# A change to a kernel

A Trainium2 kernel in raw Bass. Each change is traced through the code before it is run; then its result is given, and at the end why.

## The inputs

From the reference program:

~~~python
D_MODEL = 2048
BATCH = 1
SEQ = 256
DEPTH = 1
DEC_BATCH = 8
DEC_SEQ = 4
PAST_LEN = 2048
PAGE_SIZE = 128
D_MIX = D_MODEL
D_MLSTM = D_MIX // 2
N_HEADS = 4
HEAD_DIM = D_MLSTM // N_HEADS
D_CONV = D_MIX - D_MLSTM
CONV_WIDTH = 31
D_FF = 5632
CHUNK = 64
EPS = 1e-6
FFN_RES = 0.5
D_IN = 4 * D_MLSTM + 2 * D_CONV + 2 * N_HEADS
kernel_name = "hymba_mlstm_conformerconv_macaron_step"
_drawn_inputs = setup_inputs
def setup_inputs(seed: int = 0) -> dict:
    key = jax.random.key(seed)
    ks = iter(jax.random.split(key, 40))
    nrm = lambda shape, s: jax.random.normal(next(ks), shape, jnp.float32) * s
    gain = lambda shape: 1.0 + nrm(shape, 0.05)
    Lr = DEPTH
    b_f = jnp.broadcast_to(jnp.linspace(3.0, 6.0, N_HEADS, dtype=jnp.float32), (Lr, N_HEADS)) + nrm((Lr, N_HEADS), 0.01)
    return {
        "x_prompt": nrm((BATCH, SEQ, D_MODEL), 1.0),
        "x_sample": nrm((DEC_BATCH, DEC_SEQ, D_MODEL), 1.0),
        "state_mlstm_C": nrm((Lr, DEC_BATCH, N_HEADS, HEAD_DIM, HEAD_DIM), 0.1),
        "state_mlstm_n": nrm((Lr, DEC_BATCH, N_HEADS, HEAD_DIM), 0.1),
        "state_mlstm_m": nrm((Lr, DEC_BATCH, N_HEADS), 1.0),
        "state_conv": nrm((Lr, DEC_BATCH, CONV_WIDTH - 1, D_CONV), 0.5),
        "g_ffn1_pre": gain((Lr, D_MODEL)),
        "w_ffn1_gate": nrm((Lr, D_MODEL, D_FF), D_MODEL ** -0.5),
        "w_ffn1_up": nrm((Lr, D_MODEL, D_FF), D_MODEL ** -0.5),
        "w_ffn1_down": nrm((Lr, D_FF, D_MODEL), D_FF ** -0.5),
        "g_ffn1_post": gain((Lr, D_MODEL)),
        "g_mix_pre": gain((Lr, D_MODEL)),
        "w_in": nrm((Lr, D_MODEL, D_IN), D_MODEL ** -0.5),
        "b_igate": nrm((Lr, N_HEADS), 0.1),
        "b_fgate": b_f,
        "w_dw": nrm((Lr, CONV_WIDTH, D_CONV), CONV_WIDTH ** -0.5),
        "b_dw": nrm((Lr, D_CONV), 0.02),
        "g_conv_ln": gain((Lr, D_CONV)),
        "b_conv_ln": nrm((Lr, D_CONV), 0.02),
        "w_out": nrm((Lr, D_MIX, D_MODEL), D_MIX ** -0.5),
        "g_mix_post": gain((Lr, D_MODEL)),
        "g_ffn2_pre": gain((Lr, D_MODEL)),
        "w_ffn2_gate": nrm((Lr, D_MODEL, D_FF), D_MODEL ** -0.5),
        "w_ffn2_up": nrm((Lr, D_MODEL, D_FF), D_MODEL ** -0.5),
        "w_ffn2_down": nrm((Lr, D_FF, D_MODEL), D_FF ** -0.5),
        "g_ffn2_post": gain((Lr, D_MODEL)),
    }
def setup_inputs(seed=0):
    import zlib
    import numpy as np
    out = dict(_drawn_inputs(seed))
    spreads = {}
    factors = {'b_dw': 3.473, 'b_conv_ln': 7.614, 'g_ffn2_post': 3.455}
    for name, (base, spread) in spreads.items():
        noise = np.random.default_rng([zlib.crc32(name.encode()), seed]).standard_normal(out[name].shape)
        drawn = base * np.exp(spread * noise) if base else spread * noise
        out[name] = __import__('jax').numpy.asarray(drawn.astype(out[name].dtype))
    for name, factor in factors.items():
        out[name] = (out[name] * factor).astype(out[name].dtype)
    return out
~~~

## The kernel

This version passes the check below. Parts that the changes do not touch are left out, as marked.

~~~python
from contextlib import ExitStack
import concourse.bass as bass
import concourse.mybir as mybir
import numpy as np
F32 = mybir.dt.float32
F32R = mybir.dt.float32r
ALU = mybir.AluOpType
ACT = mybir.ActivationFunctionType
AX_X = mybir.AxisListType.X
P = 128
D_MODEL = 2048
D_FF = 5632
SEQ = 256
NB, NT = 8, 4
NS = NB * NT
TOK = SEQ + NS
H, DH = 4, 256
DC = DH // P
D_MLSTM = H * DH
D_CONV = D_MODEL - D_MLSTM
TAPS = 31
# ... lines 22 to 25 left out
CH = 8
# ... lines 27 to 35 left out
NEXT_SPLITS = {4: 5, 5: 8, 6: 10, 7: 12, 8: 14, 9: 15}
NEXT_LOW = {4: 7, 5: 9, 6: 11, 7: 13, 8: 15, 9: 16, 10: 16, 11: 16}
# ... lines 38 to 43 stand in the diff
DOWN_PIECES = [XC * n // CH for n in FF_HALVES]
FFN_PIECES = sum(UP_PIECES) + sum(DOWN_PIECES)
# ... lines 46 to 48 left out
OUT_P, OUT_T = EARLY_P + H * HEAD_TILES * XC // CH, EARLY_T + H * HEAD_TILES
# ... lines 50 to 57 left out
R_BM, R_EM, R_WI, R_GK, ROWS = 0, TOK, 2 * TOK, 2 * TOK + NS, 3 * TOK + NS
# ... lines 59 to 68 left out
GATE_M = 32
TAP_PAIRS = (4, 3, 3, 4)
TAPS_FROM = (13, 10, 10, 10)
LATE = (2, 0, 0, 3)
# ... lines 73 to 76 left out
Q_GROUP = 4
# ... lines 78 to 80 left out
        for n, kind in enumerate(("a0", "b0", "a1", "b1")):
            if (h, kind) != EARLY:
                kinds[CONV_AT[h] // 2 + n] = (h, kind)
        for n, kind in enumerate(("k0", "k1", "v0", "v1", "q0", "q1")):
            kinds[KEYS_AT[h] // 2 + n] = (h, kind)
        for n, kind in enumerate(("o0", "o1")):
            kinds[GATE_O_AT[h] // 2 + n] = (h, kind)
    return kinds
TILE_KINDS = tile_kinds()
def tile_of(h, kind):
    return EARLY_T if (h, kind) == EARLY else HEAD_T + TILE_KINDS.index((h, kind))
# ... lines 92 to 107 left out
        self.eng, self.sem, self.base, self.k, self.i, self.per = eng, sem, 0, 0, None, 0
# ... lines 109 to 117 left out
def hybrid_layer_kernel(nc, stream, x_in, vecs, gate_w, gate_vec, c_in, n_in, conv_in,
                        y_out, cp_out, np_out, cs_out, ns_out, m_out, conv_out):
    with ExitStack() as ctx:
        def sb(name, shape, dt=F32):
            return ctx.enter_context(nc.sbuf_tensor(name, shape, dt))
        def sem(name):
            return ctx.enter_context(nc.semaphore(name))
# ... lines 125 to 131 left out
        ident = sb("ident", [P, P])
# ... lines 133 to 141 left out
        scr = sb("scr", [P, 7, TOK])
        arena = [-(-nc.sbuf_base // 32) * 32]
        pad_bytes = -(-4 * PADT // 32) * 32
        def place(name, shape, dt=F32, where=None):
            t = nc.alloc_sbuf_tensor_at(name, shape, dt, offset=where if where is not None else arena[0])
            if where is None:
                arena[0] += -(-4 * int(np.prod(shape[1:])) // 32) * 32
            return t
# ... lines 150 to 156 stand in the diff
        y_at = arena[0]
        y = place("y", [P, XC, TOK])
# ... lines 159 to 163 left out
        qkvo = place("qkvo", [P, 4, DC, TOK])
        yc = place("yc", [P, CC, TOK])
        c_at = arena[0]
        C = place("C", [P, NB, DC, DH])
# ... lines 168 to 172 left out
        cpr = place("cpr", [P, DC, DH])
        bc = place("bc", [P, 2, ROWS])
        vtok = place("vtok", [P, 2, DH])
        k4 = place("k4", [P, DH], F32R)
        v4 = place("v4", [P, DH], F32R)
        vs = place("vs", [P, DH])
# ... lines 179 to 186 left out
        gwt_at = vm_at + 4 * 5 * TOK
# ... lines 188 to 194 stand in the diff
        prod_at = arena[0]
        prod = place("prod", [P, NT, NB, TAPS])
# ... lines 197 to 212 left out
        gv = place("gv", [H, 2 + NB])
# ... lines 214 to 219 stand in the diff
        kv4 = cpr[:, :, :].rearrange("p c e -> p (c e)").rearrange("p (a c m) -> p a c m", a=2, c=DC)
        psum = ctx.enter_context(nc.psum_tensor("bank", [P, 8, 512], F32))
        bank = [psum[:, i, :] for i in range(8)]
# ... lines 223 to 235 left out
        tile_evicted = sem("tile_evicted")
# ... lines 237 to 250 left out
        rows_stored, bc_landed = sem("rows_stored"), [sem(f"bc_landed{n}") for n in range(2)]
# ... lines 252 to 256 left out
        tr_done, dec_hi, dec_lo, vm_ready, tr_evicted = (sem("tr_done"), sem("dec_hi"), sem("dec_lo"),
                                                         sem("vm_ready"), sem("tr_evicted"))
        kv4_ready = sem("kv4_ready")
# ... lines 260 to 262 left out
        sc_done, st_ready, num_done, rden_ready, ro_ready = (sem("sc_done"), sem("st_ready"), sem("num_done"),
                                                             sem("rden_ready"), sem("ro_ready"))
        osig_ready, hm_ready, hm_hi, mix_ready, kg_ready = (
            sem("osig_ready"), sem("hm_ready"), sem("hm_hi"), sem("mix_ready"), sem("kg_ready"))
# ... lines 267 to 275 left out
                                                  sem("x_second"))
# ... lines 277 to 285 stand in the diff
            return vec[:, k:k + 1]
# ... lines 287 to 299 left out
        def conv_a(h, j):
            return scr[:, j if h == 0 else 0, :]
        def conv_b(h, j):
            return scr[:, 5 + j if h == 0 else 1, :]
# ... lines 304 to 362 left out
        def _(pe):
# ... lines 364 to 377 left out
            def project(T, g, tper, gper, i, between=None):
                tile_start(T, tper, i)
                for n in range(XC // CH):
                    piece_start(g + n, gper, i)
                    for j in range(CH):
                        k = n * CH + j
                        last = multiply(T, g + n, j, k, xh, xl, k == 0, k == XC - 1)
# ... lines 385 to 388 left out
            def project_first(T, g, x_from):
# ... lines 390 to 412 left out
                for k in range(1, XC):
# ... lines 414 to 430 left out
                    for t, n, j in blocks:
                        last = pe.matmul(out[t], whi[:, w[t], cols[t]], xl[:, k, :], start=False, stop=k == XC - 1)
                        if j == CH - 1:
                            last.then_inc(piece_done, 1)
            def keep_warm(n, out=bank[0]):
                for _ in range(n):
                    pe.matmul(out[:, 0:P], ones[:, :], ones[:, :], start=True, stop=True)
            def feature_sums():
                pe.matmul(bank[4][:, 0:TOK], ones[:, :], y[:, 0, :], start=True, stop=True).then_inc(norm_sum, 1)
            def token_sums(src, first, last, rest=0):
                for c, lo in enumerate(BLOCKS):
                    if rest and c == 1:
                        pe.wait_ge(sq_rest, rest)
                    mm = pe.matmul(bank[4][:, c:c + 1], src[:, lo:lo + P], ones[:, 0:1],
                                   start=first and c == 0, stop=last, skip_group_check=True)
                if last:
                    mm.then_inc(norm_sum, 1)
            def post_norm(stage, banks):
# ... lines 449 to 451 left out
                token_sums(sq[:, 1, :], False, True, stage + 1)
# ... lines 453 to 459 stand in the diff
                        mm = pe.transpose(bank[b][:, lo:lo + P], nfac[:, c:c + 1].broadcast_to([P, P]), ident[:, :])
                    mm.then_inc(norm_row, 1)
            def down(T, g, tiles, n_chunks, tper, gper, i, h_from, half):
                for f in range(tiles * n_chunks):
# ... lines 464 to 470 left out
                    last = multiply(T + t, g + f // CH, f % CH, k, hh, hl, k == 0 and not (kept and half),
                                    k == n_chunks - 1 and not (kept and half == 0), LAST_BANK if kept else None)
                    if f % CH == CH - 1:
                        last.then_inc(piece_done, 1)
            def ffn(g, T, h_from, x_from, sums):
                for half, n in enumerate(FF_HALVES):
# ... lines 477 to 506 left out
            def gate_parts():
# ... lines 508 to 511 left out
                for r in range(XC // Q_GROUP):
                    for j in range(Q_GROUP):
                        mm = pe.matmul(bank[7][GATE_M * j:GATE_M * (j + 1), 0:TOK], gwt[:, r * Q_GROUP + j, :],
                                       x[:, r * Q_GROUP + j, :], start=r == 0, stop=r == XC // Q_GROUP - 1,
                                       skip_group_check=True, tile_position=(0, GATE_M * j))
                mm.then_inc(gates_part, 1)
            def gate_sums():
                pe.wait_ge(sel_ready, 2)
                pe.wait_ge(gates_kept, 1)
                pe.matmul(bank[7][0:NS + H, 0:TOK], sel[:, :], scr[:, 4, :], start=True, stop=True).then_inc(gates_done, 1)
            def token_columns():
                pe.wait_ge(args_ready, 1)
                pe.wait_ge(rows_ready, 5)
                pe.wait_ge(tile_evicted, tile_of(0, "k1") + 1)
                turn8 = ident[0:NS + H, 0:2 * NS].rearrange("p (a m) -> p a m", m=NS)[:, :, 0:H]
                for t in range(3):
                    mm = pe.matmul(bank[7][:, 2 * H * t:2 * H * (t + 1)], both[:, t * P:(t + 1) * P], turn8,
                                   start=True, stop=True)
                mm.then_inc(colT_done, 1)
            def to_token_major(h):
                pe.wait_ge(kv4_ready, h + 1)
# ... lines 533 to 535 left out
                for j, src in enumerate((2, 1)):
                    for c in range(DC):
# ... lines 538 to 550 stand in the diff
                k, q = qkvo[:, 1, :, :], qkvo[:, 0, :, :]
                for lo, n, s, l in ((0, SEQ, 0, 0), (SEQ, P, P, P)):
# ... lines 553 to 555 left out
                for c in range(DC):
                    mm = pe.matmul(bank[7][:, SEQ + P:SEQ + P + NS], kv4[:, 0, c, :], q[:, c, SEQ:TOK],
                                   start=(c == 0), stop=(c == DC - 1))
                mm.then_inc(sc_done, 1)
            def query_memory(h):
# ... lines 561 to 565 left out
                for r in range(NB // Q_GROUP):
                    for c in range(DC):
                        for j in range(Q_GROUP):
                            mm = pe.matmul(bank[4][NS * j:NS * (j + 1), 0:DH], qw[:, c, r, :],
# ... lines 570 to 572 left out
                mm.then_inc(qc_done, 1)
            def denominators(h):
                pe.wait_ge(st_ready, h + 1)
                pe.wait_ge(sums_ready, h + 1)
                out = bank[7]
                pe.matmul(out[:, 0:P], ones[:, :], st[:, 0:P], start=True, stop=False, skip_group_check=True)
# ... lines 579 to 587 stand in the diff
                    pe.matmul(out[:, 0:SEQ], vtok[:, 0, cols], st[:, 0:SEQ], start=True, stop=False,
                              skip_group_check=True)
                    pe.matmul(out[:, P:SEQ], vtok[:, 1, cols], st[:, SEQ:SEQ + P], start=False, stop=True,
                              skip_group_check=True)
                    pe.matmul(out[:, SEQ:TOK], qct[:, cols], st[:, SEQ + P:SEQ + P + NS], start=False, stop=True,
                              skip_group_check=True).then_inc(num_done, 1)
            def update_memory(h, b):
# ... lines 595 to 599 left out
                out = bank[4 if b % 2 else 7]
                for c in range(DC):
# ... lines 602 to 628 stand in the diff
                pe.matmul(bank[4][:, 0:TOK], ones[:, :], ysum[:, :], start=True, stop=True).then_inc(ln_sum, 1)
            def ln_squares():
# ... lines 631 to 660 left out
            for p in range(MIX_FROM, MIX):
# ... lines 662 to 667 left out
                for j in range(CH):
                    k = p % 2 * CH + j
                    last = multiply(T, g, j, k, xh, xl, k == 0, k == XC - 1)
# ... lines 671 to 681 left out
            for n in range(4 * early):
# ... lines 683 to 689 left out
                last = multiply(OUT_T + q, OUT_P + p, j, k, mh, ml, k == 0, False)
                if j == CH - 1:
                    last.then_inc(piece_done, 1)
                between(MIX + p, j)
            for n in range(4 * CC):
# ... lines 695 to 700 left out
                last = multiply_conv(OUT_T + q, OUT_P + 3 + p, j, k, False)
                if j == CH - 1:
                    last.then_inc(piece_done, 1)
                between(MIX + 3 + p, j)
            piece_start(OUT_P + 7, 0, None)
            pe.wait_ge(mix_ready, 2 * H)
            for q in range(4):
                for n in range(DC):
                    last = multiply(OUT_T + q, OUT_P + 7, DC * q + n, early + n, mh, ml, False, n == DC - 1)
                if q < 3:
                    last.then_inc(out0_done, 1)
            last.then_inc(piece_done, 1)
            def out_half(T, g, lo, i):
                piece_start(g, 8, i)
                for j in range(CH):
                    if lo:
                        last = multiply_conv(T, g, j, j, j == CH - 1)
                    else:
                        last = multiply(T, g, j, j, mh, ml, j == 0, False)
                last.then_inc(piece_done, 1)
# ... lines 721 to 726 left out
            post_norm(1, (4, 5))
# ... lines 728 to 740 stand in the diff
                if g >= PIECES:
# ... lines 742 to 745 left out
                act.activation(whi[:, g % SLOTS, :], raw[:, g % SLOTS, :], ACT.Copy).then_inc(hi_ready, 1)
            def load_table(k, func):
                act.activation(warm[:, k:k + 1], ones[:, 0:1], func)
            def pre_root(k):
                act.wait_ge(norm_sum, k + 1)
                act.activation(scr[:, 6, :], bank[4][:, 0:TOK], ACT.Sqrt, scale=1.0 / D_MODEL, bias=eps[:, 0:1])\
# ... lines 752 to 756 left out
            def early_operands(pre, post):
                act.activation(scr[:, 0, :], x[:, 0, :], ACT.Copy, scale=gain(pre, 0)).then_inc(old_first, 1)
                act.activation(y[:, 1, :], y[:, 1, :], ACT.Copy, scale=gain(post, 1)).then_inc(y_second, 1)
            def x_operands(g, pre, stage, splits):
                n_new, n_x = (XC - 2) * stage, XC * (stage + 1)
                act.wait_ge(norm_row, 2 * stage + 2)
                act.activation(rpost[:, :], bank[5][:, 0:TOK], ACT.Copy).then_inc(rpost_ready, 1)
                for c in range(1, XC):
# ... lines 765 to 767 left out
                    if c == 1:
                        act.wait_ge(x_ready, n_x + 1)
                        act.activation(x[:, 0, :], bank[6][:, 0:TOK], ACT.Copy).then_inc(x_first, 1)
# ... lines 771 to 774 left out
                    act.activation(xh[:, c, :], x[:, c, :], ACT.Copy, scale=gain(pre, c)).then_inc(x_hi, 1)
# ... lines 776 to 779 left out
            def first_operands():
# ... lines 781 to 799 left out
                act.activation(whi[:, 1, HALF:PIECE], raw[:, 1, HALF:PIECE], ACT.Copy).then_inc(hi_ready, 1)
# ... lines 801 to 809 left out
            def ffn(g, T, f_from, sq_from, norm_at):
                for half, n in enumerate(FF_HALVES):
                    def gate_up(i, T, f, k, before, after):
                        for p in before:
                            split_hi(p, 8, i)
                        act.wait_ge(tile_evicted, at(T + 1, 4, i))
                        if i is not None or f >= 1:
                            act.wait_ge(gated, at(f, 2, i))
                        act.activation(scr[:, 2, :], scr[:, f % 2, :], ACT.Sigmoid).then_inc(sig_ready, 1)
# ... lines 819 to 821 left out
                        act.activation(hh[:, k, :], scr[:, 4, :], ACT.Copy).then_inc(h_hi, 1)
# ... lines 823 to 835 left out
                            gate_up(i, T + 2 * jj, f_from + jj, i * 2 + jj, (g4 + 3, g4 + 4), (g4 + 5, g4 + 6))
# ... lines 837 to 843 stand in the diff
                    if half == 0:
# ... lines 845 to 851 left out
            def last_squares(src):
                act.activation(sq[:, 1, 0:P], src[:, 0:P], ACT.Square).then_inc(sq_ready, 1)
                act.activation(sq[:, 1, P:TOK], src[:, P:TOK], ACT.Square).then_inc(sq_rest, 1)
            def down_body(g, T, tiles, n, per, i, half, sq_from, d0, norm_at):
                t = 0
                for p in range(per):
                    split_hi(g + p + LOOK, per, i)
                    if (p + 1) * CH >= (t + 1) * n:
                        if half == 1:
# ... lines 861 to 865 left out
                            if c < XC - 1:
                                act.wait_ge(tile_evicted, T + t + 1)
                                src = y[:, c, :]
                            else:
                                act.wait_ge(piece_done, g + per)
                                src = bank[LAST_BANK][:, 0:TOK]
                            act.wait_ge(ssq_added, SQ_BUFS + sq_from + c - 1)
                            if c < XC - 1:
                                act.activation(sq[:, c % 2, :], src, ACT.Square).then_inc(sq_ready, 1)
# ... lines 875 to 896 left out
            def gate_rows():
# ... lines 898 to 906 left out
                act.dma_start(row_copy[:, 0:R_GK], rows[:, :]).then_inc(rows_stored, 16)
                act.dma_start(row_copy[:, R_GK:ROWS], rowg[:, 0:TOK]).then_inc(rows_stored, 16)
            def conv_part(h, c):
                if h == 0 and c == 9:
                    act.wait_ge(tile_evicted, tile_of(0, "b1") + 1)
                    act.activation(scr[:, 2:4, :], scr[:, 5:7, :], ACT.Sigmoid).then_inc(sigb_ready, 2)
                if h and c in (4, 8):
                    j = int(c > 4)
                    act.wait_ge(tile_evicted, tile_of(h, f"b{j}") + 1)
                    act.wait_ge(u_ready, 2 * h + j)
                    act.activation(scr[:, 2, :], scr[:, 1, :], ACT.Sigmoid).then_inc(sigb_ready, 1)
# ... lines 918 to 920 left out
                    act.dma_start(upad[:, :, DEC_AT:UP_W], conv_in[h]).then_inc(hist_landed, 16)
# ... lines 922 to 927 stand in the diff
                if k == 6 and h:
# ... lines 929 to 934 left out
                if h == 0 and k == 6:
                    act.wait_ge(rows_stored, 32)
                    spread_rows(0)
                    spread_rows(1)
                if k == 9:
# ... lines 940 to 945 left out
                    act.activation(wt[:, 0:SEQ], bc[:, h % 2, R_BM:R_BM + SEQ], ACT.Exp, bias=col[:, 0, h:h + 1])
                    act.activation(wt[:, SEQ:SEQ + P], bc[:, h % 2, R_BM + P:R_BM + SEQ], ACT.Exp, bias=col[:, 2, h:h + 1])
# ... lines 948 to 950 left out
                if k == 8:
                    act.wait_ge(tile_evicted, tile_of(h, "v1") + 1)
                    for n in range(2):
                        last = act.activation(kv4[:, n, :, :].rearrange("p c (j t) -> p c j t", j=P // NS),
# ... lines 955 to 961 stand in the diff
                    if h:
                        act.wait_ge(qc_evicted, h)
# ... lines 964 to 980 stand in the diff
                    for b in range(4 * (k - 12), 4 * (k - 11)):
                        act.activation(vm[:, b, :], v4[:, :].bitcast(F32), ACT.Copy, scale=mask[:, b:b + 1])\
# ... lines 983 to 986 left out
            def gate_part(h, o):
                if o in (2, 4):
                    e = o // 2 - 1
                    act.wait_ge(tile_evicted, tile_of(h, f"o{e}") + 1)
# ... lines 991 to 994 left out
                    act.activation(qkvo[:, 3, e, :], scr[:, 3, :], ACT.Sigmoid).then_inc(osig_ready, 1)
                if o in ((7, 7) if h == H - 1 else (5, 7)):
                    for e in (0, 1) if h == H - 1 else ((o - 5) // 2,):
                        act.wait_ge(hm_ready, 2 * h + e + 1)
                        act.activation(mh[:, h * DC + e, :], bank[5 + e][:, 0:TOK], ACT.Copy).then_inc(hm_hi, 1)
            def ln_part(p):
                if p == MIX - 6:
# ... lines 1002 to 1007 left out
                    act.activation(scr[:, 0, :], yc[:, 7, :], ACT.Square).then_inc(ln_sq, 1)
                if p == MIX - 3:
                    act.wait_ge(ln_var, 1)
                    act.activation(scr[:, 2, :], scr[:, 1, :], ACT.Sqrt).then_inc(ln_sd, 1)
# ... lines 1012 to 1043 left out
            def out_squares(t, first, i):
                act.wait_ge(tile_evicted, at(OUT_T + t + 1, 4, i))
                act.wait_ge(ssq_added, at(SQ_BUFS + XC - 1 + t - 1, 4, i))
                if first:
                    act.wait_ge(mix_ready, 2 * H)
# ... lines 1049 to 1062 left out
            last = bank[(OUT_T + XC - 1) % 4][:, 0:TOK]
# ... lines 1064 to 1066 left out
            last_squares(last)
            act.activation(y[:, XC - 1, :], last, ACT.Copy).then_inc(tile_evicted, 1)
# ... lines 1069 to 1097 stand in the diff
            link = chain.link
            def split_lo(g, per=0, i=None):
# ... lines 1100 to 1104 left out
            def pre_factor(k):
                dve.wait_ge(norm_sd, k + 1)
                dve.reciprocal(rstd[:, :], scr[:, 6, :]).then_inc(rstd_ready, 1)
# ... lines 1108 to 1198 left out
            def evict_scaled(T, tper, i, out, k=None):
                src = bank[tile_bank(T)][:, 0:TOK]
# ... lines 1201 to 1244 left out
            def down_body(g, T, tiles, n, per, i, half, d0):
                t = 0
                for p in range(per):
                    split_lo(g + p + LOOK, per, i)
                    if (p + 1) * CH >= (t + 1) * n:
                        t += 1
                        if d0 + t == XC:
                            if half == 0:
                                dve.memset(mark[:, :], 0.0).then_inc(tile_evicted, 1)
# ... lines 1254 to 1256 left out
                        src = bank[(T + t - 1) % 4][:, 0:TOK]
                        if half == 0:
                            ins = dve.tensor_copy(out, src)
                        else:
                            ins = dve.tensor_tensor(out, src, out, ALU.add)
                        ins.then_inc(tile_evicted, 1)
            def evict(p):
                h, kind = TILE_KINDS[p // 2 - 1]
                T = HEAD_T + p // 2 - 1
                j = int(kind[1])
                src = bank[tile_bank(T)][:, 0:TOK]
                dve.wait_ge(piece_done, HEAD_P + p)
                if kind[0] == "a":
                    if h:
                        dve.wait_ge(u_ready, 2 if (h, j) == (1, 1) else 2 * h + j)
                    ins = dve.tensor_tensor(conv_a(h, j), src, rstd[:, :], ALU.mult)
                elif kind[0] == "b":
                    if h:
                        dve.wait_ge(sigb_ready, 2 * h + j)
                    ins = dve.tensor_tensor(conv_b(h, j), src, rstd[:, :], ALU.mult)
                elif kind[0] == "k":
# ... lines 1278 to 1283 stand in the diff
                else:
                    if 2 * h + j:
                        dve.wait_ge(osig_ready, 2 * h + j)
                    ins = dve.tensor_tensor(scr[:, 3, :], src, rstd[:, :], ALU.mult)
                ins.then_inc(tile_evicted, 1)
# ... lines 1289 to 1317 left out
            for k in range(2):
                last = dve.tensor_scalar(padded(igp, k), compact(raw_i, k), gv[:, 0:1], None, ALU.add)
# ... lines 1320 to 1325 left out
            for row in (lfm, lfb):
                for k in range(2):
                    last = dve.scalar_tensor_tensor(out=padded(row, k), in0=compact(g_f, k), scalar=0.0,
                                                    in1=compact(log_f, k), op0=ALU.min, op1=ALU.subtract)
            link(last)
            dve.wait_ge(tile_evicted, EARLY_T + 1)
# ... lines 1332 to 1354 left out
            def tap(h, j, k):
# ... lines 1356 to 1362 left out
                else:
                    dve.wait_ge(tap_chain, n - 1)
                    ins = dve.scalar_tensor_tensor(out=out, in0=up_prompt(j, SEQ, k), scalar=w, in1=acc,
# ... lines 1366 to 1371 stand in the diff
                        dve.wait_ge(red_ready, n)
                    windows = bass.AP(upad, j * UP_W + DEC_AT, [[2 * UP_W, P], [1, NT], [DEC_W, NB], [1, TAPS]])
                    taps = bass.AP(vec, V_TAP + n * TAPS, [[VEC, P], [0, NT], [0, NB], [1, TAPS]])
                    dve.tensor_tensor(prod[:, :, :, :], windows, taps, ALU.mult).then_inc(prod_ready, 1)
                    dve.wait_ge(prod_ready, n + 1)
                    y_dec = yc[:, n, SEQ:TOK].rearrange("p (b t) -> p t b", t=NT)
                    dve.tensor_reduce(y_dec, prod[:, :, :, :], AX_X, ALU.add).then_inc(red_ready, 1)
# ... lines 1379 to 1397 left out
            def head_part(h, k):
                late = LATE[h] > 0
                if k == 7 and h == 0:
                    dve.wait_ge(colT_done, 1)
# ... lines 1402 to 1407 stand in the diff
                        dve.scalar_tensor_tensor(out=v4[r:r + NS, :], in0=bank[7][r:r + NS, 0:DH],
# ... lines 1409 to 1411 left out
                    dve.tensor_tensor(k4[half, :], bank[7][half, DH:2 * DH], k4[half, :].bitcast(F32), ALU.subtract)\
                       .then_inc(dec_lo, 1)
                if k == 12:
                    dve.wait_ge(tile_evicted, tile_of(h, "q1") + 1)
                    dve.wait_ge(bc_landed[h % 2], 16 * (h // 2 + 1))
                    if h:
                        dve.wait_ge(num_done, 3 * h)
                    n, groups = Q_GROUP * NT, NB // Q_GROUP
                    w = bc[:, h % 2, R_WI:R_GK].rearrange("p (r i) -> p r i", r=groups).unsqueeze(1)
                    link(dve.tensor_tensor(bass.AP(qw, 0, [[DC * groups * NS, P], [groups * NS, DC], [NS + n, groups], [1, n]]),
                                           qkvo[:, 0, :, SEQ:TOK].rearrange("p c (r i) -> p c r i", r=groups),
                                           w.broadcast_to([P, DC, groups, n]), ALU.mult))
                    for r in range(groups):
                        old = n0[:, h, :, Q_GROUP * r:Q_GROUP * (r + 1)].unsqueeze(3).broadcast_to([P, DC, Q_GROUP, NT])
                        last = dve.tensor_tensor(qwn[:, :, n * r:n * (r + 1)].rearrange("p c (b t) -> p c b t", t=NT),
                                                 qw[:, :, r, n * r:n * (r + 1)].rearrange("p c (b t) -> p c b t", t=NT),
                                                 old, ALU.mult)
                    link(last)
                    dve.tensor_tensor(qwn[:, 0, :], qwn[:, 0, :], qwn[:, 1, :], ALU.add).then_inc(qw_ready, 1)
                if k == 13:
                    dve.wait_ge(sc_done, h + 1)
                    dve.wait_ge(w_ready, h + 1)
                    if h:
                        dve.wait_ge(num_done, 3 * h)
# ... lines 1436 to 1442 stand in the diff
                                      again[:, P:P + NS].rearrange("p (r j t) -> p r j t", j=Q_GROUP, t=NT),
                                      own, ALU.add).then_inc(st_ready, 1)
                    dve.tensor_tensor(scr[:, 4, P:SEQ], again[:, 0:P], st[:, P:SEQ], ALU.add)
                    dve.tensor_tensor(scr[:, 4, SEQ:TOK], again[:, P:P + NS], qwn[:, 0, :], ALU.add)\
                       .then_inc(sums_ready, 1)
                if k == (16 if late else 15):
                    dve.wait_ge(qc_done, h + 1)
                    dve.wait_ge(turn_ready, 2)
                    dve.scalar_tensor_tensor(out=qct[:, :], in0=bank[4][:, 0:DH], scalar=turn[:, 0:1], in1=vs[:, :],
# ... lines 1452 to 1454 left out
                if k == 14 and not late:
                    new_normaliser(h)
                if k == 15:
                    dve.wait_ge(num_done, 3 * h + 1)
                    den = bank[7][:, 0:TOK]
                    link(dve.scalar_tensor_tensor(out=scr[:, 4, :], in0=den, scalar=-1.0,
                                                  in1=bc[:, h % 2, R_EM:R_EM + TOK], op0=ALU.mult, op1=ALU.max))
                    dve.tensor_tensor(scr[:, 4, :], den, scr[:, 4, :], ALU.max).then_inc(den_ready, 1)
                    dve.wait_ge(den_ready, h + 1)
                    dve.reciprocal(scr[:, 4, :], scr[:, 4, :]).then_inc(rden_ready, 1)
                first = k - 16 - LATE[h]
                for b in ((0, 1, 2), (3, 4), (5, 6, 7))[first] if 0 <= first < 3 else ():
                    dve.wait_ge(cu_done, NB * h + b + 1)
                    src = bank[4 if b % 2 else 7][:, :]
# ... lines 1469 to 1474 left out
            def new_normaliser(h):
                dve.wait_ge(kg_ready, h + 1)
# ... lines 1477 to 1483 left out
            def gate_part(h, o):
                late = h == H - 1
# ... lines 1486 to 1496 left out
            def ln_part(p):
# ... lines 1498 to 1511 left out
                if p == MIX - 3:
                    dve.wait_ge(ln_sqsum, 1)
                    dve.wait_ge(sigb_ready, 2 * H)
                    dve.tensor_scalar(scr[:, 1, :], mean, 1.0 / D_CONV, EPS, ALU.mult, ALU.add).then_inc(ln_var, 1)
# ... lines 1516 to 1534 left out
            for p in range(MIX_FROM, MIX + 8):
# ... lines 1536 to 1543 left out
                if p >= MIX:
                    ln_part(p)
# ... lines 1546 to 1558 stand in the diff
                    if p >= 4:
                        dve.wait_ge(piece_done, at(OUT_P + p + 1, 8, i))
# ... lines 1561 to 1575 left out
        def _(pool):
# ... lines 1577 to 1676 left out
            for n, (cm, step) in enumerate(((1, 0), (-1, 1))):
                for r in range(NB // Q_GROUP):
                    for lo, hi, at0 in ((0, 3, NS), (3, 4, 12 - (NS + NT) * 3)):
                        last = pool.affine_select(out=turns[:, r, lo:hi, :], in_=turns[:, r, lo:hi, :],
# ... lines 1681 to 1683 left out
                last.then_inc(cap_ready if n else pool_chain, 1)
# ... lines 1685 to 1688 left out
            def conv_part(h, c):
                for j in ((0, 1) if c == 11 else ()) if h == 0 else {7 if h == 1 else 5: (0,), 9: (1,)}.get(c, ()):
# ... lines 1691 to 1695 left out
                    a, sig = qkvo[:, 3, 0, :] if (h, f"a{j}") == EARLY else conv_a(h, j), conv_sig(h, j)
# ... lines 1697 to 1705 left out
            def head_part(h, k):
                if k == 8:
# ... lines 1708 to 1711 left out
                    pool.tensor_tensor(wt[:, SEQ + P:SEQ + P + NS], bc[:, h % 2, R_BM + SEQ:R_BM + TOK], cap[:, :], ALU.add)\
                        .then_inc(cap_added, 1)
# ... lines 1714 to 1720 stand in the diff
                if k == 10:
                    pool.wait_ge(w_exp, h + 1)
# ... lines 1723 to 1725 left out
            def gate_part(h, o):
                if o in (3, 5):
# ... lines 1728 to 1730 left out
                    pool.tensor_tensor(qkvo[:, 3, e, :], qkvo[:, 3, e, :], scr[:, 4, :], ALU.mult).then_inc(ro_ready, 1)
# ... lines 1732 to 1767 left out
def _pieces(w, order):
    chunks = w.reshape(w.shape[0] // P, P, w.shape[1] // P, P)
    flat = np.array(order).reshape(-1, CH, 2)
# ... lines 1771 to 1786 left out
def kernel(**inputs):
# ... lines 1788 to 1799 left out
    late = [(q, k) for q in range(4) for k in range(DC * (H - 1), CH)]
# ... lines 1801 to 1843 left out
~~~

## The check

Each version is built for the chip and then run in the instruction-level simulator with its race detector on. The run must end, and the outputs must be finite and agree with the reference within bounds. A version can fail by a data race, a semaphore race, a deadlock, NaN or inf, wrong values, a read of memory that it has not written, or a refusal by the build. The simulator fills memory that was never written with NaN and refuses most reads of bytes that still belong to an earlier tile.

## Change 1, to the kernel above

~~~diff
--- before.py
+++ after.py
@@ -38,6 +38,7 @@
 LAST_GROUPS = ((0, 2), (2, 4), (4, 6), (6, 8), (8, 10), (10, 11))
 LAST_POOL = ((11, 12), (12, 14), (14, 16))
 LAST_BANK = 5
+LATE_BANK = (7, 6, 5, 7)
 BLOCKS = (0, P, TOK - P)
 FIRST = 5
 UP_PIECES = [2 * n * XC // CH for n in FF_HALVES]
@@ -150,7 +151,8 @@
         xl_at = arena[0]
         xl = place("xl", [P, XC, TOK], F32R)
         row_copy = nc.dram_tensor("row_copy", [H, ROWS], F32, kind="Internal").ap()
-        late = nc.dram_tensor("late", [H, P, 4, DH], F32, kind="Internal").ap()
+        turned_v = nc.dram_tensor("turned_v", [H, SEQ // NS, NS, DC, P // NS, NS], F32, kind="Internal").ap()
+        turned_k = nc.dram_tensor("turned_k", [H, SEQ // NS, NS, DC, P // NS, NS], F32, kind="Internal").ap()
         mix_at = arena[0]
         hh = place("hh", [P, FF_HALVES[0], TOK], F32R)
         hl = place("hl", [P, FF_HALVES[0], TOK], F32R)
@@ -188,7 +190,7 @@
         gwt = place("gwt", [P, XC, GATE_M], F32, gwt_at)
         assert gwt_at + 4 * XC * GATE_M <= vm_at + 4 * NB * DH
         vm = place("vm", [P, NB, DH], F32R)
-        late_kv = place("late_kv", [P, H, 4, DH], F32, xl_at)
+        late_kv = place("late_kv", [P, 2, 2 * H, DH], F32, xl_at)
         late_c = place("late_c", [P, H, DC, DH], F32, vm_at)
         upad_at = arena[0]
         upad = place("upad", [P, 2, UP_W])
@@ -214,6 +216,12 @@
         mout = place("mout", [H, 1 + NB])
         assert arena[0] <= nc.sbuf_usable_end, (arena, nc.sbuf_usable_end)
         rowc, rowg = both[0:H, :], both[NS:NS + H, :]
+        def squares(h):
+            flat = prod[:, :, :, :].rearrange("p t b k -> p (t b k)") if h < H - 1 else bc[:, 0, :]
+            return flat[:, 0:DC * SEQ].rearrange("p (c s) -> p c s", c=DC)
+        key_squares = qkvo[:, 2, :, :].rearrange("p c t -> p (c t)")[:, 0:DC * SEQ].rearrange("p (c s) -> p c s", c=DC)
+        def by_token(a, h):
+            return a[h].rearrange("j b c i a -> (j b) (c i a)").rearrange("(t p) e -> p t e", p=P)
         ysum = rpost
         own = bass.AP(ident, 0, [[P, P], [Q_GROUP * NT, NB // Q_GROUP], [NS + NT, Q_GROUP], [1, NT]])
         qct = sq[:, :, :].rearrange("p a t -> p (a t)")[:, 0:DH]
@@ -277,9 +285,9 @@
         nn_ready = sem("nn_ready")
         cap_ready, cap_added = sem("cap_ready"), sem("cap_added")
         turn_ready, sums_ready = sem("turn_ready"), sem("sums_ready")
-        late_stored, late_landed = sem("late_stored"), sem("late_landed")
+        v_turned, v_stored, v_landed = sem("v_turned"), sem("v_stored"), sem("v_landed")
+        k_turned, k_stored, late_landed = sem("k_turned"), sem("k_stored"), sem("late_landed")
         late_done, late_copied = sem("late_done"), sem("late_copied")
-        turned, late_turned = sem("turned"), sem("late_turned")
         block = ctx.enter_context(nc.Block())
         def gain(name, c):
             k = GAINS.index(name) * XC + c
@@ -453,7 +461,7 @@
                 if stage < 2:
                     keep_warm(2)
                 else:
-                    key_turns(0)
+                    keep_warm(1)
                 pe.wait_ge(norm_fac, stage + 1)
                 for b in banks:
                     for c, lo in enumerate(BLOCKS):
@@ -538,13 +546,6 @@
                         mm = pe.transpose(bank[7][:, (2 * j + c) * P:(2 * j + c + 1) * P],
                                           kv4[:, src - 1, c, :], ident[:, :])
                 mm.then_inc(tr_done, 1)
-                if h:
-                    pe.wait_ge(mix_ready, 2 * h)
-                for t in range(2):
-                    for c in range(DC):
-                        mm = pe.transpose(bank[5][:, (2 * t + c) * P:(2 * t + c + 1) * P],
-                                          qkvo[:, 2, c, t * P:(t + 1) * P], ident[:, :])
-                mm.then_inc(tr_done, 1)
             def scores(h):
                 pe.wait_ge(tile_evicted, tile_of(h, "q1") + 1)
                 pe.wait_ge(dec_lo, h + 1)
@@ -579,9 +580,11 @@
                 pe.matmul(out[:, P:TOK], ones[:, :], scr[:, 4, P:TOK], start=False, stop=True, skip_group_check=True)\
                     .then_inc(num_done, 1)
             def attend(h):
-                pe.wait_ge(tr_evicted, h + 1)
+                pe.wait_ge(v_landed, 16 * (h + 1))
                 pe.wait_ge(sums_ready, h + 1)
                 pe.wait_ge(qc_evicted, h + 1)
+                if h:
+                    pe.wait_ge(mix_ready, 2 * h)
                 for e in range(DC):
                     out = bank[5 + e]
                     cols = slice(e * P, (e + 1) * P)
@@ -602,27 +605,17 @@
                     mm = pe.matmul(out[:, c * DH:(c + 1) * DH], k4[:, c * P:(c + 1) * P], vm[:, b, :],
                                    start=True, stop=True)
                 mm.then_inc(cu_done, 1)
-            def key_turns(h):
-                if h == 0:
-                    pe.wait_ge(late_landed, 16)
-                else:
-                    pe.wait_ge(late_turned, h)
-                for t in range(2):
-                    for c in range(DC):
-                        mm = pe.transpose(bank[6][:, (2 * t + c) * P:(2 * t + c + 1) * P],
-                                          late_kv[:, h, 2 + c, t * P:(t + 1) * P], ident[:, :])
-                mm.then_inc(turned, 1)
             def prompt_memory(h):
-                pe.wait_ge(late_turned, h + 1)
-                if h == 0:
+                pe.wait_ge(late_landed, 32)
+                if h == 2:
                     pe.wait_ge(rpost_ready, 3)
-                if h > 1:
-                    pe.wait_ge(late_copied, h - 1)
-                out = bank[(5, 7)[h % 2]]
+                if h == 3:
+                    pe.wait_ge(late_copied, 1)
+                out = bank[LATE_BANK[h]]
                 for c in range(DC):
                     for t in range(2):
-                        mm = pe.matmul(out[:, c * DH:(c + 1) * DH], late_kv[:, h, 2 + t, c * P:(c + 1) * P],
-                                       late_kv[:, h, t, :], start=(t == 0), stop=(t == 1))
+                        mm = pe.matmul(out[:, c * DH:(c + 1) * DH], late_kv[:, 1, 2 * h + t, c * P:(c + 1) * P],
+                                       late_kv[:, 0, 2 * h + t, :], start=(t == 0), stop=(t == 1))
                 mm.then_inc(late_done, 1)
             def ln_mean():
                 pe.wait_ge(ysum_added, 2 * H)
@@ -728,13 +721,8 @@
             keep_warm(5)
             ffn(FFN2_P, FFN2_T, sum(FF_HALVES), 2 * XC, 3)
             post_norm(2, (4, 5))
-            key_turns(1)
-            prompt_memory(0)
-            key_turns(2)
-            prompt_memory(1)
-            key_turns(3)
-            prompt_memory(2)
-            prompt_memory(3)
+            for h in range(H):
+                prompt_memory(h)
         @block.scalar
         def _(act):
             def split_hi(g, per=0, i=None):
@@ -837,7 +825,9 @@
                     T, g = T + 2 * n, g + UP_PIECES[half]
                     if half == 1 and norm_at == 4:
                         act.wait_ge(piece_done, g)
-                        act.dma_start(late_kv[:, :, :, :], late.rearrange("h p t e -> p h t e")).then_inc(late_landed, 16)
+                        for n, a in enumerate((turned_v, turned_k)):
+                            rows_of = a.rearrange("h j b c i a -> (h j b) (c i a)").rearrange("(t p) e -> p t e", p=P)
+                            act.dma_start(late_kv[:, n, :, :], rows_of).then_inc(late_landed, 16)
                     tiles = 4 if half == 0 else 8
                     per = tiles * n // CH
                     loops = XC // tiles
@@ -922,6 +912,11 @@
                 if c == (14 if h == 0 else 11):
                     act.wait_ge(u_ready, 2 * h + 2)
                     act.dma_start(conv_out[h], upad[:, :, SEQ:UP_W]).then_inc(conv_stored, 16)
+            def store_squares(a, h, src, stored):
+                for i in range(P // NS):
+                    act.dma_start(a[h][:, :, :, i, :].rearrange("j b c a -> b c j a"),
+                                  src[NS * i:NS * (i + 1), :, :].rearrange("b c (j a) -> b c j a", a=NS))\
+                       .then_inc(stored, 16)
             def spread_rows(h):
                 act.dma_start(bc[:, h % 2, :], row_copy[h:h + 1, :].broadcast_to([P, ROWS])).then_inc(bc_landed[h % 2], 16)
             def head_part(h, k):
@@ -955,7 +950,7 @@
                                               four(qkvo[:, 1 + n, :, SEQ:TOK]), ACT.Copy)
                     last.then_inc(kv4_ready, 1)
                 if k == 10:
-                    act.wait_ge(tr_done, 2 * h + 1)
+                    act.wait_ge(tr_done, h + 1)
                     if h:
                         act.wait_ge(cu_done, NB * h)
                     act.wait_ge(turn_ready, 2)
@@ -964,17 +959,17 @@
                     act.activation(vs[:, :], bank[7][:, 0:DH], ACT.Copy, scale=turn[:, 1:2])
                     act.activation(v4[:, :], bank[7][:, 0:DH], ACT.Copy, scale=col[:, 5, h:h + 1])
                     act.activation(k4[:, :], bank[7][:, DH:2 * DH], ACT.Copy).then_inc(dec_hi, 1)
-                if k == 11:
-                    act.wait_ge(tr_done, 2 * h + 2)
+                if k == 10:
+                    act.wait_ge(v_turned, h + 1)
+                    store_squares(turned_v, h, squares(h), v_stored)
+                if k == 12:
+                    act.wait_ge(v_stored, 64 * (h + 1))
                     if h:
-                        act.wait_ge(late_stored, 32 * h)
-                    act.activation(vtok[:, :, :].rearrange("p t e -> p (t e)"), bank[5][:, :], ACT.Copy)\
-                       .then_inc(tr_evicted, 1)
-                if k == 12:
-                    act.wait_ge(tr_evicted, h + 1)
-                    act.dma_start(late[h][:, 0:2, :], vtok[:, :, :]).then_inc(late_stored, 16)
-                    act.wait_ge(kg_ready, h + 1)
-                    act.dma_start(late[h][:, 2:4, :], scr[:, 5:7, 0:SEQ]).then_inc(late_stored, 16)
+                        act.wait_ge(num_done, 3 * h)
+                    act.dma_start(vtok[:, :, :], by_token(turned_v, h)).then_inc(v_landed, 16)
+                if k == 19:
+                    act.wait_ge(k_turned, h + 1)
+                    store_squares(turned_k, h, key_squares, k_stored)
                 if k in (12, 13):
                     act.wait_ge(dec_lo, h + 1)
                     act.wait_ge(mask_ready, 1)
@@ -1069,29 +1064,20 @@
             post_root(3, 1.0)
             x_operands(FFN2_P, "g_ffn2_pre", 1, NEXT_SPLITS)
             act.wait_ge(cs_stored, 16 * H)
-            act.wait_ge(late_stored, 32 * H)
+            act.wait_ge(v_stored, 64 * H)
+            act.wait_ge(k_stored, 64 * H)
             ffn(FFN2_P, FFN2_T, sum(FF_HALVES), 2 * (XC - 1), 4)
             post_root(5, 4.0)
-            def keep_turned(h):
-                act.wait_ge(turned, h + 1)
-                act.activation(late_kv[:, h, 2:4, :].rearrange("p t e -> p (t e)"), bank[6][:, :], ACT.Copy)\
-                   .then_inc(late_turned, 1)
             def store_memory(h):
                 act.wait_ge(late_done, h + 1)
-                act.activation(late_c[:, h, :, :].rearrange("p c e -> p (c e)"), bank[(5, 7)[h % 2]][:, :], ACT.Copy)\
+                act.activation(late_c[:, h, :, :].rearrange("p c e -> p (c e)"), bank[LATE_BANK[h]][:, :], ACT.Copy)\
                    .then_inc(late_copied, 1)
                 act.wait_ge(late_copied, h + 1)
                 act.dma_start(cp_out[h], late_c[:, h, :, :]).then_inc(cp_stored, 16)
-            keep_turned(0)
             act.wait_ge(norm_row, 6)
             act.activation(rpost[:, :], bank[5][:, 0:TOK], ACT.Copy).then_inc(rpost_ready, 1)
-            keep_turned(1)
-            store_memory(0)
-            keep_turned(2)
-            store_memory(1)
-            keep_turned(3)
-            store_memory(2)
-            store_memory(3)
+            for h in range(H):
+                store_memory(h)
         @block.vector
         def _(dve):
             chain = Chain(dve, dve_chain)
@@ -1278,6 +1264,8 @@
                     ins = dve.scalar_tensor_tensor(out=qkvo[:, 1, j, :], in0=src, scalar=DH ** -0.5, in1=rstd[:, :],
                                                    op0=ALU.mult, op1=ALU.mult)
                 elif kind[0] == "v":
+                    if h:
+                        dve.wait_ge(k_stored, 64 * h)
                     ins = dve.tensor_tensor(qkvo[:, 2, j, :], src, rstd[:, :], ALU.mult)
                 elif kind[0] == "q":
                     ins = dve.tensor_tensor(qkvo[:, 0, j, :], src, rstd[:, :], ALU.mult)
@@ -1366,6 +1354,7 @@
                                                    op0=ALU.mult, op1=ALU.add)
                 ins.then_inc(tap_chain, 1)
             def conv_decode(h):
+                dve.wait_ge(v_stored, 64 * min(h + 1, H - 1))
                 for j in range(2):
                     n = 2 * h + j
                     if n:
@@ -1402,6 +1391,21 @@
                     dve.tensor_copy(col[:, :, :].rearrange("p k h -> p (k h)"), bank[7][:, 0:6 * H])\
                        .then_inc(col_ready, 1)
                     dve.wait_ge(col_ready, 1)
+                if k == 8:
+                    if h == 0:
+                        dve.wait_ge(rows_stored, 32)
+                    else:
+                        dve.wait_ge(v_stored, 64 * h)
+                    dve.wait_ge(tile_evicted, tile_of(h, "v1") + 1)
+                    for c in range(DC):
+                        last = dve.transpose(out=squares(h)[:, c, :], in_=qkvo[:, 2, c, 0:SEQ])
+                    last.then_inc(v_turned, 1)
+                if k == 18:
+                    dve.wait_ge(kg_ready, h + 1)
+                    dve.wait_ge(kv4_ready, h + 1)
+                    for c in range(DC):
+                        last = dve.transpose(out=key_squares[:, c, :], in_=scr[:, 5 + c, 0:SEQ])
+                    last.then_inc(k_turned, 1)
                 if k == 11:
                     dve.wait_ge(dec_hi, h + 1)
                     for r in (NS, 3 * NS):
@@ -1436,7 +1440,6 @@
                         dve.wait_ge(ro_ready, 2 * h)
                     n = SEQ + P
                     dve.tensor_tensor(st[:, 0:n], bank[7][:, 0:n], wt[:, 0:n], ALU.mult)
-                    dve.wait_ge(tr_evicted, h + 1)
                     again = bank[5][:, 0:P + NS]
                     link(dve.tensor_tensor(again, bank[7][:, SEQ:n + NS], wt[:, SEQ:n + NS], ALU.mult))
                     dve.tensor_tensor(st[:, n:n + NS].rearrange("p (r j t) -> p r j t", j=Q_GROUP, t=NT),
@@ -1546,13 +1549,13 @@
                 split_lo(HEAD_P + p + LOOK)
             def out_evict(t, i):
                 dve.tensor_copy(y[:, at(t, 4, i), :], bank[(OUT_T + t) % 4][:, 0:TOK]).then_inc(tile_evicted, 1)
+            dve.wait_ge(v_stored, 64 * H)
             for t in range(4):
                 if t < 3:
                     dve.wait_ge(out0_done, t + 1)
                 else:
                     dve.wait_ge(piece_done, OUT_P + 8)
                 out_evict(t, None)
-            dve.wait_ge(late_stored, 32 * H)
             with dve.Fori(1, XC // 4 - 1) as i:
                 for p in range(8):
                     split_lo(OUT_P + p + LOOK, 8, i)
@@ -1714,7 +1717,7 @@
                     pool.wait_ge(tile_evicted, tile_of(h, "k1") + 1)
                     if h:
                         pool.wait_ge(nn_ready, h)
-                        pool.wait_ge(late_stored, 32 * h)
+                        pool.wait_ge(k_turned, h)
                     for c in range(DC):
                         last = pool.tensor_tensor(scr[:, 5 + c, :], qkvo[:, 1, c, :], bc[:, h % 2, R_GK:R_GK + TOK], ALU.mult)
                     last.then_inc(kg_ready, 1)
~~~

### Trace

1. Hunks in order.
   - Constants: `LATE_BANK = (7, 6, 5, 7)`.
   - DRAM: `late` goes; `turned_v` and `turned_k` come, [4, 8, 32, 2, 4, 32] each.
   - `late_kv` becomes [P, 2, 8, 256] at `xl_at`.
   - Helpers: `squares`, `key_squares` and `by_token` appear.
   - Semaphores: `v_turned`, `v_stored`, `v_landed`, `k_turned`, `k_stored` replace `late_stored`, `turned`, `late_turned`.
   - PE: `key_turns(0)` becomes `keep_warm(1)`; the bank 5 transposes of v go; `attend` waits on `v_landed` and `mix_ready`; `key_turns` goes; `prompt_memory` reads the new layout and `LATE_BANK`.
   - ACT: `ffn` loads `late_kv` by two DMAs; `store_squares` is new; head parts 10, 11, 12 and 19 change; the tail is simplified.
   - DVE: v eviction waits on `k_stored`; `conv_decode` waits on `v_stored`; transposes are added at k == 8 and 18; `tr_evicted` goes at 13; the wait before `out_evict` changes.
   - Pool: `late_stored` becomes `k_turned`.

2. Is the block layout right? By the Trainium skill's VectorE page, a DVE transpose acts on independent 32×32 blocks. So `squares[32i+b, c, 32j+a]` is feature c·128+32i+a of token 32j+b. `store_squares` writes strip i to `a[h][j, b, c, i, a]`, for b over the 32 source partitions. Flattening to (j b)(c i a) gives token by feature. Tokens 0, 127 and 255 land at (t, p) = (0,0), (0,127), (1,127), as `attend` expects.

3. Does the late load fit? `late_kv` takes 2·8·256·4 = 16384 bytes, the same as 4·4·256·4 before. Flattening h, j, b gives 1024 rows, and t = 2h + t'. `prompt_memory` takes keys from `late_kv[:, 1, 2 * h + t, ...]` and values from `late_kv[:, 0, 2 * h + t, :]`, matching the enumerate order v, k. Both DMAs raise `late_landed`, and the wait is 32, their total.

4. Do the semaphore counts hold? Four DMAs per head raise `v_stored` by 64. Head 0 waits 64; head 3 waits 256; ACT waits at k == 12 before any later head's store, so increments of two heads cannot mix. For `k_stored`, head h's v eviction waits 64·h, and `k_turned` of head h follows that in DVE order, so ACT's next store follows too. `v_landed` goes 16, 32, 48, 64; head h+1's load waits `num_done` 3(h+1), which PE reaches only past its `v_landed` wait.

5. Is `squares` free when written? Heads 0 to 2 use `prod`: 4·8·31 = 992 elements against 512. `conv_decode(h)` waits `v_stored` at 64, 128, 192, 192. Where `conv_decode` is called is left out, so whether its wait could precede the matching store cannot be settled. Head 3 uses `bc[:, 0, :]`, with ROWS = 3·288 + 32 = 896 elements. Head 2's last printed DVE read of that slot is at k == 15, earlier on the same engine and covered by DVE's wait on `den_ready` there.

6. `key_squares` covers 512 of the 576 flat elements of `qkvo[:, 2]`, decode columns of c = 0 included. `kv4_ready` h+1 orders ACT's copy of those columns before k == 18, and `kg_ready` orders Pool's writes of `scr[:, 5:7]`. The previous occupant, v, was read by the k == 8 transposes, whose results ACT had stored before vtok could land. Pool's next write to `scr` waits `k_turned` h, which covers the DVE read.

7. Removed waits. `tr_evicted` protected bank 5 from DVE's `again` writes at k == 13; PE no longer writes transposes there. For a head, PE's remaining use of bank 5 is `attend`, with `mix_ready` 2h added before its matmuls. DVE's own write to bank 5 waits `num_done` 3h and `ro_ready` 2h; the wait on `hm_hi`, which head h−1's reader on ACT raises, is in lines left out.

8. Now the ACT `ffn` hunk. The enclosing loop is `for half, n in enumerate(FF_HALVES):`. Inside it, for half 1 with `norm_at == 4`, the added line reads `for n, a in enumerate((turned_v, turned_k)):`. Does that disturb the outer n? Python has one scope here, so after the inner loop n = 1. The very next statements are `tiles = 4 if half == 0 else 8` and `per = tiles * n // CH`. With half = 1, `per` = 8·1 // 8 = 1.

9. Could the true n be 1, making this harmless? The halves add up to 5632/128 = 44. For half 0, `per = 4·n // 8` over four loops must cover `DOWN_PIECES` = 16·n//8 = 2n, so n is even, and 44 − n is even too. So half 1's n cannot be 1. The first `ffn` call on ACT is spared, because the branch needs `norm_at == 4`, passed only with `FFN2_P`. Half 0 of that second call is spared also.

10. Run half 1's down phase by hand. `loops` = 16 // 8 = 2. The proper body makes n calls of `split_hi(g + p + LOOK, per, i)` in a trip, 2n calls in all. With `per` = 1, `down_body` runs `for p in range(per)` once: one split, for p = 0. The second trip gives another. So ACT raises `hi_ready` at most 2 times instead of nearly 2n. PE and DVE have their own n: DVE's `down_body` still runs `split_lo` for the full range, and PE's `down` covers `tiles * n_chunks` products. PE's pieces need `whi`, written only by ACT in `split_hi` with `.then_inc(hi_ready, 1)`. The body of `piece_start` is left out, but it is the place of PE's wait for its pieces in a passing kernel.

11. Can ACT catch up? After the loop it goes to `post_root(5, 4.0)`, which depends on the norm sums from PE, and those follow all down pieces. PE stands at the first piece whose high half was never made; ACT stands on PE's norm; DVE stops on `piece_done`. Nothing else writes those `whi` slots. That is a closed wait.

12. Could a race appear earlier? With n = 1, `(p + 1) * CH >= (t + 1) * n` holds once per trip, so ACT squares too few tiles. The early-threshold hazard is `act.wait_ge(piece_done, g + per)` for c = XC − 1, but one tile per trip hardly reaches c = 15. The y reads still wait on `tile_evicted`. Tail lines are left out, so a premature bank 5 read by ACT stays possible but unproved.

13. Weighing: the block layout, counts and aliases hold where printed. The rebinding of n is certain on every schedule and starves PE of weight pieces in the second half of FFN2. A race from the wrong thresholds is the lesser alternative. The forecast is a hang.

Verdict before the run: it deadlocks (chance of passing: 3 in 100).

### Result

The version deadlocked.

~~~text
DeadlockException: Deadlock detected!
simulate(): machine quiescent with 19 timeline(s) still parked — deadlock:
  core 0 I-10636: parked on SemWait { wait: SyncWait { sync_type: semaphore, id: 136, ant_name: Some("tile_evicted"), wait_mode: sem_ge_imm, wait_value: Some(289), wait_reg: None }, receive_overhead_ns: 4 }
  core 0 I-12928: parked on SemWait { wait: SyncWait { sync_type: semaphore, id: 130, ant_name: Some("hi_ready"), wait_mode: sem_ge_imm, wait_value: Some(621), wait_reg: None }, receive_overhead_ns: 7 }
  core 0 I-13771: parked on SemWait { wait: SyncWait { sync_type: semaphore, id: 130, ant_name: Some("hi_ready"), wait_mode: sem_ge_imm, wait_value: Some(622), wait_reg: None }, receive_overhead_ns: 35 }
[cut]
~~~

## Trying a fix

Steps 8 to 11 found this. The parked waits on "hi_ready" for 621 and 622 fit high halves that the Scalar engine never made; "tile_evicted" at 289 likely is its own wait behind them. The message is cut. The new loop needs a name other than `n`.

~~~diff
--- before.py
+++ after.py
@@ -826,7 +826,7 @@
                     if half == 1 and norm_at == 4:
                         act.wait_ge(piece_done, g)
-                        for n, a in enumerate((turned_v, turned_k)):
+                        for part, a in enumerate((turned_v, turned_k)):
                             rows_of = a.rearrange("h j b c i a -> (h j b) (c i a)").rearrange("(t p) e -> p t e", p=P)
-                            act.dma_start(late_kv[:, n, :, :], rows_of).then_inc(late_landed, 16)
+                            act.dma_start(late_kv[:, part, :, :], rows_of).then_inc(late_landed, 16)
                     tiles = 4 if half == 0 else 8
                     per = tiles * n // CH
~~~

With `part` as the index, `n` keeps the length of the second half, so `per` again covers every down piece and `hi_ready` can reach the waited counts. The two loads still fill planes 0 and 1 of `late_kv` and raise `late_landed` to 32. No count or space changes. What remains is the tail that the hang hid: `prompt_memory` in banks 7, 6, 5 and 7, and the values stored in `cp_out`. Their printed waits look complete. Chance of passing: 86 in 100.

The patched version passed the check.

The pass confirms that a separate name for the inner index ends the deadlock, and that the storing, loading and tail of the change hold under the check; the patched version was not run on a chip. The patch cures the fault, adds no wait and gives up no overlap or part of the change. The printed code shows no other loop that rebinds a name still needed. That `tile_evicted` at 289 is the Scalar engine's wait rests on left-out lines.

## Why change 1 failed

The deciding rule is Python's: a `for` makes no scope of its own, so both loops of ACT's `ffn` share one name, while PE and DVE keep their own. Before the change, the load of `late_kv` was one `act.dma_start` with no loop, so nothing stood between the outer `n` and its use in `per`.

A chip would hang too: the emitted program lacks the increments, and the Trainium skill's page on debugging hangs lists unsatisfiable semaphore waits as a cause. No chip run was made.

The trace in hindsight. Step 8 decided it, with the count in step 10.

Step 11 is false in "ACT stands on PE's norm" and "DVE stops on `piece_done`". None of the three waits shown is on a norm semaphore or on `piece_done`. ACT's wait is likely the one on `tile_evicted`, inside `down_body` and before `post_root(5, 4.0)`; DVE's is likely on `hi_ready`, in `split_lo`.

Step 10's "The second trip gives another" likely never happened for the same reason; the printed lines do not prove it. Its "written only by ACT in `split_hi`" is too narrow: the printed `first_operands` also writes `whi` and raises `hi_ready`, for early pieces, and so does DVE's `next_high`, in lines left out.

Step 9's claim that the first call is spared, step 10's view of `piece_start` and step 12's estimate rest on left-out lines.

The patched version keeps the lines on `conv_decode` and bank 5 that steps 5 and 7 left open, and it passed, so the check found no fault in either.

To carry over. When a change adds a loop to Python code that generates instructions, check whether its loop variable reuses a name of the same function that later lines still read, and recompute what those lines derive from it, trip counts among them. Then compare that engine's increments with what the other engines wait for.
